# A change to a kernel

A Trainium2 kernel in raw Bass. Each change is traced through the code before it is run; then its result is given, and at the end why.

## The inputs

From the reference program:

~~~python
D_MODEL = 1024
BATCH = 1
SEQ = 256
DEPTH = 2
N_META = 16
N_EVEN = (DEPTH + 1) // 2
N_ODD = DEPTH // 2
EPS = 1e-6
CONV_CH = D_MODEL // 2
CONV_WIDTH = 31
SB_HEADS = 8
SB_HEAD_DIM = 64
SB_WIDTH = SB_HEADS * SB_HEAD_DIM
Q_BLOCK = 128
EVEN_IN = 2 * CONV_CH + 3 * SB_WIDTH
EVEN_MIX = CONV_CH + SB_WIDTH
LRU_WIDTH = 1408
LRU_BLOCKS = 16
LRU_BLOCK_DIM = LRU_WIDTH // LRU_BLOCKS
LRU_CONV_WIDTH = 4
LRU_C = 8.0
D_FF = 2688
N_EXPERTS = 8
TOP_K = 2
D_FF_EXPERT = 3584
kernel_name = 'hybrid_conv_stickbreak_rglru_moe'
_drawn_inputs = setup_inputs
def setup_inputs(seed: int = 0) -> dict:
    key = jax.random.key(seed)
    ks = list(jax.random.split(key, 40))
    D = D_MODEL
    PE, PO = N_EVEN, N_ODD
    def nrm(k, shape, scale):
        return scale * jax.random.normal(k, shape, jnp.float32)
    def gain(k, shape):
        return 1.0 + 0.05 * jax.random.normal(k, shape, jnp.float32)
    u = jax.random.uniform(ks[26], (PO, LRU_WIDTH), jnp.float32, 0.9, 0.999)
    p = u ** (1.0 / LRU_C)
    lru_lambda = jnp.log(p) - jnp.log1p(-p)
    return {
        'x': nrm(ks[0], (BATCH, SEQ, D), 1.0),
        'meta_tokens': nrm(ks[1], (N_META, D), 1.0),
        'mix_norm_even': gain(ks[2], (PE, D)),
        'w_in_even': nrm(ks[3], (PE, D, EVEN_IN), D ** -0.5),
        'conv_w': nrm(ks[4], (PE, CONV_WIDTH, CONV_CH), CONV_WIDTH ** -0.5),
        'conv_b': nrm(ks[5], (PE, CONV_CH), 0.01),
        'conv_ln_g': gain(ks[6], (PE, CONV_CH)),
        'conv_ln_b': nrm(ks[7], (PE, CONV_CH), 0.01),
        'q_norm_g': gain(ks[8], (PE, SB_HEAD_DIM)),
        'k_norm_g': gain(ks[9], (PE, SB_HEAD_DIM)),
        'w_out_even': nrm(ks[10], (PE, EVEN_MIX, D), EVEN_MIX ** -0.5),
        'ffn_norm_even': gain(ks[11], (PE, D)),
        'ffn_w_gate': nrm(ks[12], (PE, D, D_FF), D ** -0.5),
        'ffn_w_up': nrm(ks[13], (PE, D, D_FF), D ** -0.5),
        'ffn_w_down': nrm(ks[14], (PE, D_FF, D), D_FF ** -0.5),
        'mix_norm_odd': gain(ks[15], (PO, D)),
        'w_in_odd': nrm(ks[16], (PO, D, 2 * LRU_WIDTH), D ** -0.5),
        'lru_conv_w': nrm(ks[17], (PO, LRU_CONV_WIDTH, LRU_WIDTH), LRU_CONV_WIDTH ** -0.5),
        'lru_conv_b': nrm(ks[18], (PO, LRU_WIDTH), 0.01),
        'gate_r_w': nrm(ks[19], (PO, LRU_BLOCKS, LRU_BLOCK_DIM, LRU_BLOCK_DIM), LRU_BLOCK_DIM ** -0.5),
        'gate_r_b': nrm(ks[20], (PO, LRU_WIDTH), 0.01),
        'gate_i_w': nrm(ks[21], (PO, LRU_BLOCKS, LRU_BLOCK_DIM, LRU_BLOCK_DIM), LRU_BLOCK_DIM ** -0.5),
        'gate_i_b': nrm(ks[22], (PO, LRU_WIDTH), 0.01),
        'lru_lambda': lru_lambda,
        'w_out_odd': nrm(ks[23], (PO, LRU_WIDTH, D), LRU_WIDTH ** -0.5),
        'ffn_norm_odd': gain(ks[24], (PO, D)),
        'router_w': nrm(ks[25], (PO, D, N_EXPERTS), D ** -0.5),
        'moe_w_gate': nrm(ks[27], (PO, N_EXPERTS, D, D_FF_EXPERT), D ** -0.5),
        'moe_w_up': nrm(ks[28], (PO, N_EXPERTS, D, D_FF_EXPERT), D ** -0.5),
        'moe_w_down': nrm(ks[29], (PO, N_EXPERTS, D_FF_EXPERT, D), D_FF_EXPERT ** -0.5),
    }
def setup_inputs(seed=0):
    import zlib
    import numpy as np
    out = dict(_drawn_inputs(seed))
    spreads = {}
    factors = {'conv_ln_b': 3.759, 'q_norm_g': 2.806, 'gate_r_b': 31.391, 'gate_i_b': 8.0}
    for name, (base, spread) in spreads.items():
        noise = np.random.default_rng([zlib.crc32(name.encode()), seed]).standard_normal(out[name].shape)
        drawn = base * np.exp(spread * noise) if base else spread * noise
        out[name] = __import__('jax').numpy.asarray(drawn.astype(out[name].dtype))
    for name, factor in factors.items():
        out[name] = (out[name] * factor).astype(out[name].dtype)
    return out
~~~

## The kernel

This version passes the check below. Parts that the changes do not touch are left out, as marked.

~~~python
import numpy as np
import concourse.bass as bass
from concourse import mybir
from contextlib import ExitStack
F32 = mybir.dt.float32
F32R = mybir.dt.float32r
I32 = mybir.dt.int32
ALU = mybir.AluOpType
ACT = mybir.ActivationFunctionType
AX = mybir.AxisListType
D = 1024
SEQ = 256
META = 16
T = SEQ + META
KD = D // 128
EPS = 1e-6
CONV_CH = 512
CONV_W = 31
HEADS = 8
HD = 64
CT = CONV_CH // 128
# ... lines 22 to 35 left out
VEC = {}
# ... lines 37 to 42 left out
NVEC = _at
QSTART = (0, 128, 256)
# ... lines 45 to 55 left out
NCON = _at
RANK_OF_ITEM = (0, 4, 1, 5, 2, 6, 3, 7)
LARGE = 4
def shape_constants():
    c = np.zeros((128, NCON), np.float32)
    p = np.arange(128)[:, None]
    m = np.arange(128)[None, :]
    def put(name, a):
        c[:, CON[name][0]:CON[name][0] + CON[name][1]] = a
    put("ident", p == m)
    put("headblk", p // HD == m // HD)
    put("tri_ge", p >= m)
    put("tri_lt", p < m)
    put("iota", m)
    mask = np.zeros((128, NS), np.float32)
    for ch in range(3):
        key = KSTART[ch] + p
        query = np.arange(QSTART[ch], T)[None, :]
        mask[:, QOFF[ch]:QOFF[ch] + QCOUNT[ch]] = (key < query) & (key >= 128 * ch)
    put("mask", mask)
    put("negmask", -mask)
    e = np.arange(NE)
    put("tie", (e[None, :] < e[:, None]).reshape(1, -1))
    put("erow", e[None, :])
    put("first", 1000.0 * (e[None, :] == 0))
    put("turn_of", np.repeat(np.array(RANK_OF_ITEM[1:]), NE)[None, :])
    return c
# ... lines 83 to 85 left out
BAND_TILES = [(m, g, i) for ms in BAND_UNITS for m in ms for g in range(2) for i in band_inputs(m)]
def unit_table():
    units = []
    for c in range(2):
        units.append(("w_in_even", 256 * c, KD, 256))
        units.append(("w_in_even", CONV_CH + 256 * c, KD, 256))
    for c in range(4):
# ... lines 93 to 98 stand in the diff
        w = min(256, D_FF - 256 * c)
        units.append(("ffn_w_gate", 256 * c, KD, w))
        units.append(("ffn_w_up", 256 * c, KD, w))
    for c in range(4):
        for k0 in range(0, KF, 8):
            units.append(("ffn_w_down", (256 * c, k0), min(8, KF - k0), 256))
    for c in range((KL + 1) // 2):
        for base in (LRU, 0):
            units.append(("w_in_odd", base + 256 * c, KD, min(256, LRU - 256 * c)))
    at = 0
    for ms in BAND_UNITS:
        n = sum(2 * len(band_inputs(m)) for m in ms)
        units.append(("band", at, n, 128))
        at += n
    for k0 in range(0, KL, 2):
# ... lines 114 to 130 stand in the diff
WIDTH = 2048
PER_ITEM = 3 * sum(WIDTHS) * D // (128 * WIDTH)
assert PER_ITEM % MOE_RAW == 0 and PER_ITEM % HI == 0
# ... lines 134 to 139 left out
assert [m for ms in RECUR_AT.values() for m in ms] == list(range(KL))
# ... lines 141 to 154 left out
def trunk_kernel(nc, a, out):
    base = [(nc.sbuf_base + 63) // 64 * 64]
    ctx = ExitStack()
    def sb(name, shape, dt=F32):
        n = 4
        for s in shape[1:]:
            n *= s
        t = nc.alloc_sbuf_tensor_at(name, shape, dt, offset=base[0])
        base[0] += (n + 31) // 32 * 32
        return t
    with ctx:
# ... lines 166 to 168 left out
        whi = [sb(f"whi{i}", [128, WIDTH], F32R) for i in range(HI)]
        con = sb("con", [128, NCON])
        vec = sb("vec", [128, NVEC])
# ... lines 172 to 181 left out
        mix_hi = sb("mix_hi", [128, KD, T], F32R)
        mix_lo = sb("mix_lo", [128, KD, T], F32R)
        qf = sb("qf", [128, CT, T])
        kf = sb("kf", [128, CT, T])
        vf = sb("vf", [128, 3, 512])
# ... lines 187 to 193 stand in the diff
        ww = sb("ww", [128, 2, 2, NS])
        e_end = base[0]
# ... lines 196 to 226 left out
        gain = sb("gain", [128, D])
# ... lines 228 to 277 left out
        P = ctx.enter_context(nc.psum_tensor("P", [128, 8, 512], F32))
# ... lines 279 to 281 left out
        def v(name, i=0, n=1):
            o = VEC[name][0] + i
            return vec[:, o:o + n]
        def sem(name):
            return ctx.enter_context(nc.semaphore(name))
# ... lines 287 to 295 left out
        lo_ready = sem("lo_ready")
        unit_used = sem("unit_used")
        sq_ready, ss_ready, root_ready, nf_ready, nhi_ready, norm_ready = (
            sem(n) for n in ("sq_ready", "ss_ready", "root_ready", "nf_ready", "nhi_ready", "norm_ready"))
        dve_step = sem("dve_step")
        act_step = sem("act_step")
# ... lines 302 to 309 stand in the diff
        qk_ss, qk_root, qk_normed = (sem(n) for n in ("qk_ss", "qk_root", "qk_normed"))
        z_done, zm_ready, ln_ready, l_ready, r_done, wz_ready, wexp_ready, w_ready, pv_done = (
            sem(n) for n in ("z_done", "zm_ready", "ln_ready", "l_ready", "r_done", "wz_ready", "wexp_ready",
                             "w_ready", "pv_done"))
        attn_hi, attn_lo = sem("attn_hi"), sem("attn_lo")
# ... lines 315 to 339 left out
        view = {"w_in_even": km(a["w_in_even"][0]), "w_v": km(a["w_in_even"][0])[:, :, 2 * CONV_CH + 1024:EVEN_IN],
                "w_out_even": km(a["w_out_even"][0]), "ffn_w_gate": km(a["ffn_w_gate"][0]),
                "ffn_w_up": km(a["ffn_w_up"][0]), "ffn_w_down": km(a["ffn_w_down"][0]),
# ... lines 343 to 350 stand in the diff
                return view[name][:, at[1]:at[1] + k, at[0]:at[0] + w]
            return view[name][:, 0:k, at:at + w]
        def unit_width(u):
            return UNITS[u][2] * UNITS[u][3]
# ... lines 355 to 360 left out
        def lo(u):
            return raw_lo[u % RAW][:, :]
# ... lines 363 to 378 left out
        def _(sp):
# ... lines 380 to 382 left out
            sp.dma_start(vec[:, :], a["vec"]).then_inc(params_in, 16)
            for u in range(U_MOE):
                if u == 2:
                    sp.dma_start(con[:, :], a["con"]).then_inc(con_in, 16)
                if u >= RAW:
                    sp.wait_ge(unit_used, u - RAW + 1)
# ... lines 389 to 391 left out
            sp.wait_ge(unit_used, U_BAND)
            sp.dma_start(gain[:, :], a["gain"].to_broadcast([128, D])).then_inc(gain_in, 16)
# ... lines 394 to 397 left out
            def load_expert(i, e, first=False):
                def load(k, src, kk):
                    if first and k < 6:
                        sp.wait_ge(y_ready, KL)
                    elif first and k < MOE_RAW - 1:
                        sp.wait_ge(unit_used, U_MOE + (k - 6) - RAW + 1)
                    elif first and k == MOE_RAW - 1:
                        sp.wait_ge(unit_used, U_MOE)
                    else:
                        sp.wait_ge(unit_used, nth(i, PER_ITEM, U_MOE + k - MOE_RAW + 1))
# ... lines 408 to 436 left out
        @block.gpsimd
        def _(pool):
# ... lines 439 to 458 stand in the diff
                m0, n = ms[0], len(ms)
                pool.wait_ge(xb_lo_ready, len(BAND_UNITS))
                if j >= 1:
                    pool.wait_ge(xi_ready, j)
                pool.tensor_tensor(xbf[:, 0:n], xb_hi[:, m0:m0 + n].bitcast(F32), xb_lo[:, m0:m0 + n].bitcast(F32),
                                   ALU.add).then_inc(xi_sum, 1)
# ... lines 465 to 468 left out
        def _(act):
# ... lines 470 to 474 left out
            def split_hi(u):
                act.wait_ge(raw_full[u % RAW], 16 * (u // RAW + 1))
                if u >= HI:
                    act.wait_ge(unit_used, u - HI + 1)
                w = unit_width(u)
                act.activation(whi[u % HI][:, 0:w], raw[u % RAW][:, 0:w], ACT.Copy).then_inc(hi_ready, 1)
            def inverse_root(dst, total, n, ready):
                step(act.activation(dst, total, ACT.Ln, scale=1.0 / n, bias=eps[:, 0:1]))
                act.activation(dst, dst, ACT.Exp, scale=-0.5).then_inc(ready, 1)
# ... lines 484 to 487 left out
            def norm_high(n):
                act.wait_ge(ss_ready, n + 1)
                inverse_root(rs[:, 0], P[:, 7, 0:T], D, root_ready)
# ... lines 491 to 510 stand in the diff
                    if u == 3:
                        act.wait_ge(uin_ready, 1)
# ... lines 513 to 519 stand in the diff
                        act.activation(dst[:, c:c + 2], P[:, pair(u):pair(u) + 2, 0:T], ACT.Copy).then_inc(qk_copied, 1)
                        c = 2 * (u - U_Q)
                        act.activation(scr[:, c:c + 2, :], P[:, pair(u):pair(u) + 2, 0:T], ACT.Square)\
                            .then_inc(qk_squared, 1)
                    if u == U_V + 1:
                        act.wait_ge(unit_used, u + 1)
                        act.activation(vf[:, 0:2], P[:, 4:6, :], ACT.Copy)
                        act.activation(vf[:, 2], P[:, 0, :], ACT.Copy).then_inc(v_copied, 1)
                    if u >= U_K:
                        n = u - U_K
                        act.wait_ge(qk_ss, n + 1)
                        if n >= 1:
                            act.wait_ge(qk_normed, 2 * n)
# ... lines 533 to 540 stand in the diff
                    if u == U_OUT_E:
                        act.preload_act_table_set("natural_log_exp_and_others")
                    square_pair(1, u - U_OUT_E)
                    if u == U_FFN1 - 1:
                        norm_high(1)
                elif U_FFN1 <= u < U_FFN2 and (u - U_FFN1) % 2 == 1:
                    j = (u - U_FFN1) // 2
                    n = min(2, KF - 2 * j)
                    act.wait_ge(unit_used, u)
# ... lines 550 to 553 left out
                    act.activation(hid_hi[:, 2 * j:2 * j + n], fh[:, 0:n], ACT.Copy).then_inc(ffn_hi, 1)
                elif U_FFN2 <= u < U_IN_O and (u - U_FFN2) % 3 == 2:
# ... lines 556 to 558 left out
                    if u == U_IN_O - 1:
                        norm_high(2)
                        step(act.activation(sp_t[:, 0], v("lam", 0, KL), ACT.Abs))
                        act.activation(sp_t[:, 0], sp_t[:, 0], ACT.Exp, scale=-1.0).then_inc(lam_exp, 1)
                elif U_IN_O <= u < U_BAND:
# ... lines 564 to 570 left out
                    if (u - U_IN_O) % 2 == 0:
                        act.wait_ge(xb_ready, (j + 1) * LRU_CONV * 2 if n == 2 else KL * LRU_CONV)
                        act.activation(xb_hi[:, 2 * j:2 * j + n], xbf[:, 0:n], ACT.Copy).then_inc(xb_hi_ready, 1)
                    else:
                        act.wait_ge(unit_used, u + 1)
                        act.activation(gg[:, 2 * j:2 * j + n], P[:, pair(u):pair(u) + n, 0:SEQ], ACT.Gelu_apprx_tanh)\
                            .then_inc(gelu_ready, 1)
                elif U_BAND <= u < U_OUT_O:
                    j = u - U_BAND
                    act.wait_ge(unit_used, u + 1)
# ... lines 581 to 597 left out
            def attention():
                def log_part(p):
# ... lines 600 to 603 left out
                    step(act.activation(lx[:, b], zm[:, b], ACT.Abs))
                    step(act.activation(lx[:, b], lx[:, b], ACT.Exp, scale=-1.0))
# ... lines 606 to 617 stand in the diff
                            act.activation(scr[:, c], cacc[:, c], ACT.Square).then_inc(xsq_ready, 1)
                    act.wait_ge(wz_ready, p + 1)
# ... lines 620 to 622 left out
                    if p + 2 < HEADS // 2:
# ... lines 624 to 628 left out
                for c in range(CT):
# ... lines 630 to 633 left out
                    act.activation(mix_hi[:, c], uin[:, c], ACT.Copy).then_inc(ln_hi, 1)
                high(HEADS // 2 - 1)
            def decays(j0, j1):
                act.wait_ge(tanh_ready, j1)
                for j in range(j0, j1):
                    for m in BAND_UNITS[j]:
                        act.activation(rg[:, m], rg[:, m], ACT.Exp, scale=c8n[:, m:m + 1]).then_inc(decay_ready, 1)
# ... lines 641 to 643 left out
            def y_high(m):
                act.wait_ge(y_ready, m + 1)
                act.activation(xb_hi[:, m, 0:SEQ], tt[:, m, META:T], ACT.Copy).then_inc(y_hi_ready, 1)
# ... lines 647 to 650 left out
                    act.wait_ge(h_in[c // 2], 16)
                square_pair(0, c)
# ... lines 653 to 659 stand in the diff
            def split_item_hi(i, k):
                u = U_MOE + k
                act.wait_ge(moe_full[k % MOE_RAW], nth(i, 16 * (PER_ITEM // MOE_RAW), 16 * (k // MOE_RAW + 1)))
                act.wait_ge(unit_used, nth(i, PER_ITEM, u - HI + 1))
                act.activation(whi[u % HI][:, :], moe_raw[k % MOE_RAW][:, :], ACT.Copy).then_inc(hi_ready, 1)
            split_item_hi(0, 0)
            split_item_hi(0, 1)
            act.wait_ge(unit_used, U_MOE)
# ... lines 668 to 675 left out
            for c in range(2):
                act.activation(ex[:, c], lg[:, c], ACT.Exp, bias=st[:, 8 + c:9 + c]).then_inc(lexp_ready, 1)
            split_item_hi(0, 3)
            def xe_high(n, small):
# ... lines 680 to 682 left out
                act.activation(xe_hi[:, :, 0:w], x[:, :, 0:w], ACT.Copy).then_inc(xe_hi_ready, 1)
            xe_high(0, False)
            def finish(i):
                act.wait_ge(unit_used, nth(i, PER_ITEM, U_MOE + PER_ITEM))
                act.activation(ys[:, :].rearrange("p (b n) -> p b n", b=2), P[:, 4:6, :], ACT.Copy).then_inc(ys_ready, 1)
            def used(i, k):
                act.wait_ge(unit_used, nth(i, PER_ITEM, U_MOE + k + 1))
            def turn_high(i, s):
                act.wait_ge(turned, nth(i, STEPS, s + 1))
                act.activation(ht_hi[:, 0:WIDTHS[s]], turn_banks(s), ACT.Copy).then_inc(ht_hi_ready, 1)
            def sel_turned(i):
                act.wait_ge(selt_done, nth(i, 1, 1))
                act.activation(sel_t[:, :], P[:, 7, 0:2 * CHUNK], ACT.Copy).then_inc(selt_ready, 1)
# ... lines 696 to 719 left out
            def folded_high(i, s):
                act.wait_ge(h_ready, nth(i, STEPS, s + 1))
                n = WIDTHS[s] // 128
                act.activation(ht_hi[:, 0:128 * n].rearrange("p (j t) -> p j t", j=n)[:, :, 0:SMALL],
                               h_t_f[:, 0:SMALL * n].rearrange("p (j t) -> p j t", j=n), ACT.Copy).then_inc(ht_hi_ready, 1)
            def small(i, b):
                for k in range(PER_ITEM):
# ... lines 727 to 730 left out
                    for s in range(STEPS):
                        n = WIDTHS[s] // 128
                        if done == u_unit(s) - 1:
                            used(i, done)
                            act.wait_ge(turned, nth(i, STEPS, s))
                            act.activation(by_partition(silu, n), in_order(wide(0, s), n), ACT.Copy).then_inc(g_copied, 1)
# ... lines 737 to 740 left out
                        if done == u_unit(s) + n_units(s) - 1:
                            used(i, done)
                            act.wait_ge(turned, nth(i, STEPS, s))
                            act.activation(by_partition(hb, n), in_order(wide(2, s), n), ACT.Copy).then_inc(u_copied, 1)
# ... lines 745 to 761 left out
        def _(dve):
# ... lines 763 to 767 left out
            def split_lo(u):
                dve.wait_ge(hi_ready, u + 1)
                w = unit_width(u)
                dve.tensor_tensor(lo(u)[:, 0:w], raw[u % RAW][:, 0:w], whi[u % HI][:, 0:w].bitcast(F32),
                                  ALU.subtract).then_inc(lo_ready, 1)
            def inverse(dst, src, n, ready, at):
                dve.tensor_scalar(dst, src, 1.0 / n, EPS, ALU.mult, ALU.add).then_inc(ready, 1)
                dve.wait_ge(ready, at + 1)
                dve.reciprocal(dst, dst).then_inc(ready, 1)
            def norm_low(n):
                g = ("mix_norm_even", "ffn_norm_even", "mix_norm_odd")[n]
                dve.wait_ge(root_ready, n + 1)
                for c in range(5):
# ... lines 781 to 784 left out
                    if c >= 1:
                        p = slice(2 * c - 2, 2 * c)
                        dve.wait_ge(nf_ready, KD * n + 2 * c)
                        dve.wait_ge(nhi_ready, 4 * n + c)
                        dve.tensor_tensor(hn_lo[:, p], scr[:, p], hn_hi[:, p].bitcast(F32), ALU.subtract)\
# ... lines 790 to 806 stand in the diff
                    dve.wait_ge(sig_ready, c + 1)
                    dve.tensor_tensor(uin[:, 2 * c:2 * c + 2], P[:, pair(u - 1):pair(u - 1) + 2, 0:T], sg[:, :, :],
# ... lines 809 to 815 stand in the diff
                    if u == U_V + 1:
                        attention()
                elif U_OUT_E <= u < U_FFN1:
                    m = 2 * (u - U_OUT_E)
                    dve.wait_ge(unit_used, u + 1)
                    dve.tensor_tensor(h[:, m:m + 2], P[:, pair(u):pair(u) + 2, 0:T], h[:, m:m + 2], ALU.add)\
                        .then_inc(added_e, 1)
                    if u == U_FFN1 - 1:
                        dve.wait_ge(added_e, 4)
                        norm_low(1)
                elif U_FFN1 <= u < U_FFN2 and (u - U_FFN1) % 2 == 1:
                    j = (u - U_FFN1) // 2
                    n = min(2, KF - 2 * j)
                    dve.wait_ge(unit_used, u + 1)
# ... lines 830 to 836 left out
                    dve.tensor_tensor(hid_lo[:, 2 * j:2 * j + n], fh[:, 0:n],
                                      hid_hi[:, 2 * j:2 * j + n].bitcast(F32), ALU.subtract).then_inc(ffn_lo, 1)
                elif U_FFN2 <= u < U_IN_O and (u - U_FFN2) % 3 == 2:
                    c = (u - U_FFN2) // 3
                    b = 2 * (c % 3)
                    dve.wait_ge(unit_used, u + 1)
# ... lines 843 to 852 left out
            def qk_norm(n):
                x, g = (qf, "q_g") if n < 2 else (kf, "k_g")
                dve.wait_ge(qk_root, n + 1)
# ... lines 856 to 859 left out
            def attention():
# ... lines 861 to 870 left out
                def log_not(p):
# ... lines 872 to 876 left out
                    step(dve.scalar_tensor_tensor(out=ll[:, b], in0=zm[:, b], scalar=0.0, in1=lx[:, b],
                                                  op0=ALU.max, op1=ALU.add))
# ... lines 879 to 886 stand in the diff
                masked(0)
                masked(1)
                conv(CONV_PER_PAIR)
                log_not(0)
                for p in range(HEADS // 2):
                    if p + 1 < HEADS // 2:
                        log_not(p + 1)
                    if p < HEADS // 2 - 1:
# ... lines 895 to 900 stand in the diff
                        masked(p + 2)
                    if p >= 1:
                        attn_low(p - 1)
                dve.wait_ge(var_root, 1)
                dve.wait_ge(xc_ready, CT)
                for c in range(CT + 1):
                    if c < CT:
                        dve.tensor_tensor(cacc[:, c], cacc[:, c], rs[:, 0], ALU.mult).then_inc(ln_scaled, 1)
                    if c >= 1:
                        dve.wait_ge(ln_hi, c)
                        dve.tensor_tensor(mix_lo[:, c - 1], uin[:, c - 1], mix_hi[:, c - 1].bitcast(F32),
                                          ALU.subtract).then_inc(ln_lo, 1)
# ... lines 913 to 919 stand in the diff
                dve.wait_ge(lam_exp, 1)
                step(dve.tensor_scalar(s, x, 2.0, None, ALU.add))
# ... lines 922 to 925 left out
                step(dve.tensor_scalar(q, s2, 1.0 / 21, 1.0 / 19, ALU.mult, ALU.add))
# ... lines 927 to 937 left out
            def lru_conv(u):
                j = (u - U_IN_O) // 2
                n = min(2, KL - 2 * j)
                dve.wait_ge(unit_used, u + 1)
# ... lines 942 to 957 left out
                dve.tensor_tensor(xb_lo[:, 2 * j:2 * j + n], xbf[:, 0:n], xb_hi[:, 2 * j:2 * j + n].bitcast(F32),
                                  ALU.subtract).then_inc(xb_lo_ready, 1)
            def recurrence(tiles):
                for m in tiles:
# ... lines 962 to 967 left out
                    step(dve.tensor_tensor_scan(tt[:, m], rg[:, m], ig[:, m], 0.0, ALU.mult, ALU.add))
# ... lines 969 to 974 left out
                    y_low(KL - 1)
            def y_low(m):
# ... lines 977 to 987 stand in the diff
            def split_item_lo(i, k):
                u = U_MOE + k
                dve.wait_ge(hi_ready, nth(i, PER_ITEM, u + 1))
                dve.tensor_tensor(moe_lo(k), moe_raw[k % MOE_RAW][:, :], whi[u % HI][:, :].bitcast(F32),
                                  ALU.subtract).then_inc(lo_ready, 1)
            split_item_lo(0, 0)
            dve.wait_ge(unit_used, U_MOE)
            dve.wait_ge(h_tok_ready, 2)
            for c in range(2):
                dve.tensor_tensor(acc[:, c].rearrange("p (b n) -> p b n", b=2), P[:, 4 + 2 * c:6 + 2 * c, :],
                                  h_tok[:, c].rearrange("p (b n) -> p b n", b=2), ALU.add).then_inc(h2_ready, 1)
# ... lines 999 to 1105 left out
            def xe_low(n, small):
                dve.wait_ge(xe_hi_ready, nth(n, 1, 1))
                x = P[:, 6:8, :].rearrange("p b (k t) -> p (b k) t", t=CHUNK)
                if small:
                    dve.tensor_tensor(xe_hi[:, :, SMALL:CHUNK], x[:, :, SMALL:CHUNK], xe_hi[:, :, 0:SMALL].bitcast(F32),
                                      ALU.subtract).then_inc(xe_ready, 1)
                else:
                    dve.tensor_tensor(xe_lo[:, :, :], x, xe_hi[:, :, :].bitcast(F32), ALU.subtract).then_inc(xe_ready, 1)
# ... lines 1114 to 1118 left out
            def finish_add(i):
                for n in range(4):
# ... lines 1121 to 1123 left out
                    dve.scalar_tensor_tensor(out=part, in0=P[:, scatter_bank(n), :],
                                             scalar=item_gate[:, c, bass.ds(nth(i, 1, 0), 1)], in1=part,
                                             op0=ALU.mult, op1=ALU.add).then_inc(acc_added, 1)
# ... lines 1127 to 1133 left out
            def large(i, first, next_small):
                for k in range(PER_ITEM):
# ... lines 1136 to 1150 left out
                    for s in range(STEPS):
                        if s >= 1 and done == u_unit(s) - 1:
                            turn_low(i, s - 1)
                        if done == u_unit(s) + n_units(s) - 1:
                            dve.wait_ge(unit_used, nth(i, PER_ITEM, U_MOE + done + 1))
# ... lines 1156 to 1170 left out
            def folded_low(i, s):
# ... lines 1172 to 1175 left out
                dve.tensor_tensor(pair_of[:, :, SMALL:2 * SMALL], h_t_f[:, 0:SMALL * n].rearrange("p (j t) -> p j t", j=n),
                                  pair_of[:, :, 0:SMALL].bitcast(F32), ALU.subtract).then_inc(ht_ready, 1)
# ... lines 1178 to 1206 left out
        def _(pe):
            def three(dst, w_hi, w_lo, x_hi, x_lo, start, stop, weights_move=False):
                for n, (w, x) in enumerate(((w_hi, x_hi), (w_hi, x_lo), (w_lo, x_hi))):
                    lhs, rhs = (x, w) if weights_move else (w, x)
                    last = pe.matmul(dst, lhs, rhs, start=start and n == 0, stop=stop and n == 2)
                return last
            def features(u, x_hi, x_lo, bank, k0=0, start=True, stop=True, cols=slice(0, T), norm=None):
                k, w = UNITS[u][2], UNITS[u][3]
                pe.wait_ge(lo_ready, u + 1)
                n = cols.stop - cols.start
                for m in range(w // 128):
                    for kk in range(k):
                        at = kk * w + m * 128
# ... lines 1220 to 1224 left out
                last.then_inc(unit_used, 1)
# ... lines 1226 to 1231 left out
            def head_sums(n):
# ... lines 1233 to 1235 left out
                else:
                    pe.wait_ge(qk_root, n)
# ... lines 1238 to 1254 left out
            for u in (U_V, U_V + 1):
                pe.wait_ge(lo_ready, u + 1)
# ... lines 1257 to 1263 left out
                last.then_inc(unit_used, 1)
# ... lines 1265 to 1267 left out
            def scores(p):
# ... lines 1269 to 1271 left out
                for hd in range(2):
                    r = slice(HD * hd, HD * hd + HD)
                    for c in range(3):
                        last = pe.matmul(P[:, 2 * (p % 2) + hd, QOFF[c]:QOFF[c] + QCOUNT[c]],
# ... lines 1276 to 1281 stand in the diff
                    pe.wait_ge(wz_ready, p)
                for hd in range(2):
                    for c in range(3):
                        for o in range(c, 3):
                            skip = QSTART[o] - QSTART[c]
                            last = pe.matmul(P[:, 4 + hd, QOFF[c] + skip:QOFF[c] + QCOUNT[c]],
                                             cst("tri_ge") if o == c else ones[:, :],
                                             ll[:, p % 2, hd, QOFF[o]:QOFF[o] + QCOUNT[o]], start=o == c, stop=o == 2)
# ... lines 1290 to 1307 stand in the diff
            def conv_variance():
                for c in range(CT):
                    pe.wait_ge(xsq_ready, c + 1)
                    last = pe.matmul(P[:, 1, 0:T], ones[:, :], scr[:, c], start=c == 0, stop=c == CT - 1)
# ... lines 1312 to 1317 stand in the diff
                if p == HEADS // 2 - 1:
# ... lines 1319 to 1324 stand in the diff
                    values(p - 1)
            pe.wait_ge(ln_lo, CT)
            pe.wait_ge(attn_lo, CT)
            for u in range(U_OUT_E, U_FFN1):
                if u == U_OUT_E + 3:
                    pe.wait_ge(added_e, 1)
                features(u, mix_hi, mix_lo, pair(u))
                if u > U_OUT_E:
                    norm_sums(1, u - U_OUT_E - 1)
            norm_sums(1, 3)
            for u in range(U_FFN1, U_FFN2):
                j = (u - U_FFN1) // 2
                if u - 3 >= U_FFN1:
                    pe.wait_ge(ffn_h, (u - 3 - U_FFN1) // 2 + 1)
# ... lines 1339 to 1371 left out
            for u in range(U_BAND, U_OUT_O):
                j = u - U_BAND
                pe.wait_ge(xb_lo_ready, 2 if j == 0 else (KL + 1) // 2)
                pe.wait_ge(lo_ready, u + 1)
                if j >= 2:
                    pe.wait_ge(gates_ready, j - 1)
                at = 0
# ... lines 1379 to 1386 left out
                last.then_inc(unit_used, 1)
            pe.wait_ge(gates_ready, len(BAND_UNITS) - 1)
            for u in range(U_OUT_O, U_MOE):
                pe.wait_ge(lo_ready, u + 1)
                for kk in range(UNITS[u][2]):
                    m = 2 * (u - U_OUT_O) + kk
                    pe.wait_ge(y_lo_ready, m + 1)
                    for c in range(2):
                        for half in range(2):
                            at = D * kk + 512 * half
# ... lines 1397 to 1399 left out
                last.then_inc(unit_used, 1)
# ... lines 1401 to 1429 left out
            def taken(i, k):
                pe.wait_ge(lo_ready, nth(i, PER_ITEM, U_MOE + k + 1))
# ... lines 1432 to 1445 left out
            def large_in(i, unit, s, bank):
                kk_n = KD // n_units(s)
                for q in range(n_units(s)):
# ... lines 1449 to 1455 left out
                    last.then_inc(unit_used, 1)
# ... lines 1457 to 1466 left out
            def large_down(i, s):
                pe.wait_ge(ht_ready, nth(i, STEPS, s + 1))
                for q in range(n_units(s)):
# ... lines 1470 to 1478 left out
                    last.then_inc(unit_used, 1)
# ... lines 1480 to 1501 left out
            def small_in(i, unit, s, bank, between=None):
                kk_n = KD // n_units(s)
                for q in range(n_units(s)):
# ... lines 1505 to 1512 left out
                    last.then_inc(unit_used, 1)
# ... lines 1514 to 1525 left out
            def small_down(i, s):
                pe.wait_ge(ht_ready, nth(i, STEPS, s + 1))
                for q in range(n_units(s)):
# ... lines 1529 to 1535 left out
                    last.then_inc(unit_used, 1)
# ... lines 1537 to 1570 left out
def kernel(**inputs):
# ... lines 1572 to 1575 left out
    vecs = np.zeros((128, NVEC), np.float32)
    def put(name, value):
        at, n = VEC[name]
# ... lines 1579 to 1583 left out
    put("conv_b", _tiles(x["conv_b"][0]))
# ... lines 1585 to 1593 left out
    put("router", x["router_w"][0].reshape(KD, 128, NE).transpose(1, 0, 2).reshape(128, -1))
    band = np.zeros((128, len(BAND_TILES) * 128), np.float32)
    full = []
    for name in ("gate_r_w", "gate_i_w"):
        w = np.zeros((LRU, LRU), np.float32)
        for b in range(LRU // LRU_BLOCK):
            s = slice(LRU_BLOCK * b, LRU_BLOCK * (b + 1))
            w[s, s] = x[name][0, b]
# ... lines 1602 to 1609 stand in the diff
    nc = _bacc.Bacc("TRN2", target_bir_lowering=False, num_devices=1, dynamic_dma_scratch_size=2048)
    a = {name: nc.dram_tensor(f"in_{name}", arr.shape, mybir.dt.from_np(arr.dtype), kind="ExternalInput").ap()
# ... lines 1612 to 1616 left out
~~~

## The check

Each version is built for the chip and then run in the instruction-level simulator with its race detector on. The run must end, and the outputs must be finite and agree with the reference within bounds. A version can fail by a data race, a semaphore race, a deadlock, NaN or inf, wrong values, a read of memory that it has not written, or a refusal by the build. The simulator fills memory that was never written with NaN and refuses most reads of bytes that still belong to an earlier tile.

## Change 1, to the kernel above

~~~diff
--- before.py
+++ after.py
@@ -93,6 +93,8 @@
         units.append(("w_in_even", 2 * CONV_CH + 256 * c, KD, 256))
     units.append(("w_v", 0, KD // 2, 512))
     units.append(("w_v", KD // 2, KD // 2, 512))
+    for at in range(0, CONV_W, 16):
+        units.append(("diag", at, min(16, CONV_W - at), 128))
     for c in range(4):
         units.append(("w_out_even", 256 * c, KD, 256))
     for c in range((KF + 1) // 2):
@@ -114,17 +116,17 @@
         units.append(("w_out_odd", k0, min(2, KL - k0), D))
     return units
 UNITS = unit_table()
-U_CONV, U_Q, U_K, U_V, U_OUT_E = 0, 4, 6, 8, 10
-U_FFN1 = 14
+U_CONV, U_Q, U_K, U_V, U_DIAG, U_OUT_E = 0, 4, 6, 8, 10, 12
+U_FFN1 = U_OUT_E + 4
 U_FFN2 = U_FFN1 + 2 * ((KF + 1) // 2)
 U_IN_O = U_FFN2 + 12
 U_BAND = U_IN_O + 2 * ((KL + 1) // 2)
 U_OUT_O = U_BAND + len(BAND_UNITS)
 U_MOE = U_OUT_O + (KL + 1) // 2
 assert U_MOE == len(UNITS)
-PRODUCTS_PER_UNIT, CONV_PER_UNIT = 7, 7
-PRODUCTS_PER_PAIR, CONV_PER_PAIR = 12, 8
-PROD = 4
+CONV_PE = CT - 1
+CONV_PER_UNIT, CONV_PER_PAIR = 9, 10
+PAD = CONV_W - 1
 RAW = 7
 MOE_RAW = 14
 HI = 6
@@ -187,7 +189,8 @@
         uin = sb("uin", [128, CT, T])
         cacc = sb("cacc", [128, CT, T])
         sg = sb("sg", [128, 2, T])
-        prod = sb("prod", [128, PROD, T])
+        upad_hi = sb("upad_hi", [128, PAD + T], F32R)
+        upad_lo = sb("upad_lo", [128, PAD + T], F32R)
         zm = sb("zm", [128, 2, 2, NS])
         lx = sb("lx", [128, 2, 2, NS])
         ll = sb("ll", [128, 2, 2, NS])
@@ -302,8 +305,8 @@
         sig_ready = sem("sig_ready")
         uin_ready = sem("uin_ready")
         conv_step = sem("conv_step")
-        prod_ready = sem("prod_ready")
-        pool_conv = sem("pool_conv")
+        pad_set, upad_hi_ready, upad_lo_ready, conv_done, conv_copied = (
+            sem(n) for n in ("pad_set", "upad_hi_ready", "upad_lo_ready", "conv_done", "conv_copied"))
         qk_copied = sem("qk_copied")
         qk_squared = sem("qk_squared")
         v_copied = sem("v_copied")
@@ -343,8 +346,8 @@
                 "w_in_odd": km(a["w_in_odd"][0]), "w_out_odd": km(a["w_out_odd"][0])}
         def unit_source(u):
             name, at, k, w = UNITS[u]
-            if name == "band":
-                return a["band"][:, at * 128:(at + k) * 128].rearrange("p (k m) -> p k m", m=128)
+            if name in ("band", "diag"):
+                return a[name][:, at * 128:(at + k) * 128].rearrange("p (k m) -> p k m", m=128)
             if name in ("w_v", "w_out_odd"):
                 return view[name][:, at:at + k, :]
             if name == "ffn_w_down":
@@ -439,20 +442,7 @@
             pool.memset(ones[:, :], 1.0).then_inc(ones_set, 1)
             pool.memset(eps[:, :], EPS).then_inc(ones_set, 1)
             pool.wait_ge(con_in, 16)
-            def sums(x0, x1):
-                for x in range(x0, x1):
-                    n, c = x // 2 + 1, 2 + x % 2
-                    pool.wait_ge(prod_ready, x + 3)
-                    if x >= 2:
-                        pool.wait_ge(pool_conv, x - 1)
-                    pool.tensor_tensor(cacc[:, c, n:T], cacc[:, c, n:T], prod[:, x % PROD, 0:T - n], ALU.add)\
-                        .then_inc(pool_conv, 1)
-            made = [min(PRODUCTS_PER_UNIT * (U_OUT_E - U_Q) + PRODUCTS_PER_PAIR * p, 2 * CONV_W) - 2
-                    for p in range(HEADS // 2)] + [2 * (CONV_W - 1)]
-            assert made[-2] == made[-1]
-            sums(0, made[0])
             for p in range(HEADS // 2):
-                sums(made[p], made[p + 1])
                 pool.wait_ge(wexp_ready, p + 1)
                 pool.tensor_tensor(ww[:, p % 2], ww[:, p % 2], both(cst("mask")), ALU.mult).then_inc(w_ready, 1)
             for j, ms in enumerate(BAND_UNITS):
@@ -491,20 +481,6 @@
                 for c in range(4):
                     act.wait_ge(nf_ready, KD * n + 2 * c + 2)
                     act.activation(hn_hi[:, 2 * c:2 * c + 2], scr[:, 2 * c:2 * c + 2], ACT.Copy).then_inc(nhi_ready, 1)
-            products_at = [0]
-            def products(n):
-                for x in range(products_at[0], min(products_at[0] + n, 2 * CONV_W)):
-                    s, c = x // 2, 2 + x % 2
-                    w = v("conv_w", (CONV_W - 1 - s) * CT + c)
-                    if s == 0:
-                        act.activation(cacc[:, c], uin[:, c], ACT.Identity, scale=w, bias=v("conv_b", c))\
-                            .then_inc(prod_ready, 1)
-                    else:
-                        if x - 2 >= PROD:
-                            act.wait_ge(pool_conv, x - 2 - PROD + 1)
-                        act.activation(prod[:, (x - 2) % PROD, 0:T - s], uin[:, c, 0:T - s], ACT.Copy, scale=w)\
-                            .then_inc(prod_ready, 1)
-                products_at[0] = min(products_at[0] + n, 2 * CONV_W)
             def after(u):
                 if u in (1, 3):
                     act.wait_ge(unit_used, u + 1)
@@ -513,7 +489,7 @@
                     act.activation(sg[:, :, :], P[:, pair(u):pair(u) + 2, 0:T], ACT.Sigmoid).then_inc(sig_ready, 1)
                     if u == 3:
                         act.preload_act_table_set("natural_log_exp_and_others")
-                elif U_Q <= u < U_OUT_E:
+                elif U_Q <= u < U_DIAG:
                     if u < U_V:
                         dst, c = (qf if u < U_K else kf), 2 * ((u - U_Q) % 2)
                         act.wait_ge(unit_used, u + 1)
@@ -533,8 +509,8 @@
                         inverse_root(rs[:, :, :], P[:, 6:8, 0:T], HD, qk_root)
                     if u == U_Q:
                         act.wait_ge(uin_ready, 2)
+                        act.activation(upad_hi[:, PAD:PAD + T], uin[:, CONV_PE], ACT.Copy).then_inc(upad_hi_ready, 1)
                         act.wait_ge(params_in, 16)
-                    products(PRODUCTS_PER_UNIT)
                     if u == U_V + 1:
                         attention()
                 elif U_OUT_E <= u < U_FFN1:
@@ -606,12 +582,18 @@
                     act.activation(lx[:, b], lx[:, b], ACT.Ln, bias=1.0).then_inc(ln_ready, 1)
                 def high(p):
                     act.wait_ge(pv_done, p + 1)
-                    act.activation(mix_hi[:, CT + p], P[:, 6 + p % 2, 0:T], ACT.Copy).then_inc(attn_hi, 1)
+                    act.activation(mix_hi[:, CT + p], P[:, 6, 0:T], ACT.Copy).then_inc(attn_hi, 1)
                 log_part(0)
                 log_part(1)
                 for p in range(HEADS // 2):
-                    if p < HEADS // 2 - 1:
-                        products(PRODUCTS_PER_PAIR)
+                    if p == 0:
+                        split_hi(U_OUT_E)
+                    elif p == 1:
+                        act.wait_ge(conv_done, 1)
+                        act.activation(cacc[:, CONV_PE], P[:, 7, 0:T], ACT.Identity, bias=v("conv_b", CONV_PE))\
+                            .then_inc(conv_copied, 1)
+                    elif p == 2:
+                        split_hi(U_OUT_E + 1)
                     else:
                         for c in range(CT):
                             act.wait_ge(xc_ready, c + 1)
@@ -653,7 +635,7 @@
             split_hi(0)
             norm_high(0)
             for u in range(U_MOE):
-                if u >= 1:
+                if u >= 1 and u not in (U_OUT_E, U_OUT_E + 1):
                     split_hi(u)
                 if u >= 2:
                     after(u - 2)
@@ -790,17 +772,17 @@
                             .then_inc(norm_ready, 1)
             conv_at = [0]
             def conv(n):
-                for x in range(conv_at[0], min(conv_at[0] + n, 2 * CONV_W)):
-                    s, c = x // 2, x % 2
+                for x in range(conv_at[0], min(conv_at[0] + n, CONV_PE * CONV_W)):
+                    s, c = x // CONV_PE, x % CONV_PE
                     w = v("conv_w", (CONV_W - 1 - s) * CT + c)
                     if s == 0:
                         dve.tensor_scalar(cacc[:, c], uin[:, c], w, v("conv_b", c), ALU.mult, ALU.add)\
                             .then_inc(conv_step, 1)
                     else:
-                        dve.wait_ge(conv_step, x - 1)
+                        dve.wait_ge(conv_step, x - CONV_PE + 1)
                         dve.scalar_tensor_tensor(out=cacc[:, c, s:T], in0=uin[:, c, 0:T - s], scalar=w,
                                                  in1=cacc[:, c, s:T], op0=ALU.mult, op1=ALU.add).then_inc(conv_step, 1)
-                conv_at[0] = min(conv_at[0] + n, 2 * CONV_W)
+                conv_at[0] = min(conv_at[0] + n, CONV_PE * CONV_W)
             def after(u):
                 if u in (1, 3):
                     c = u // 2
@@ -809,7 +791,11 @@
                                       ALU.mult).then_inc(uin_ready, 1)
                     if u == 3:
                         dve.wait_ge(uin_ready, 2)
-                elif U_Q <= u < U_OUT_E:
+                elif U_Q <= u < U_DIAG:
+                    if u == U_Q:
+                        dve.wait_ge(upad_hi_ready, 1)
+                        dve.tensor_tensor(upad_lo[:, PAD:PAD + T], uin[:, CONV_PE], upad_hi[:, PAD:PAD + T].bitcast(F32),
+                                          ALU.subtract).then_inc(upad_lo_ready, 1)
                     if u >= U_K:
                         qk_norm(u - U_K)
                     conv(CONV_PER_UNIT)
@@ -879,8 +865,8 @@
                     dve.tensor_tensor(ll[:, b], ll[:, b], both(cst("negmask")), ALU.mult).then_inc(l_ready, 1)
                 def centre():
                     dve.wait_ge(mean_done, 1)
-                    dve.wait_ge(conv_step, 2 * CONV_W)
-                    dve.wait_ge(pool_conv, 2 * (CONV_W - 1))
+                    dve.wait_ge(conv_step, CONV_PE * CONV_W)
+                    dve.wait_ge(conv_copied, 1)
                     for c in range(CT):
                         dve.scalar_tensor_tensor(out=cacc[:, c], in0=P[:, 0, 0:T], scalar=-1.0 / CONV_CH,
                                                  in1=cacc[:, c], op0=ALU.mult, op1=ALU.add).then_inc(xc_ready, 1)
@@ -895,6 +881,8 @@
                         conv(CONV_PER_PAIR)
                     else:
                         centre()
+                    if p in (0, 2):
+                        split_lo(U_OUT_E + p // 2)
                     dve.wait_ge(r_done, p + 1)
                     dve.tensor_tensor(zm[:, p % 2], P[:, 4:6, 0:NS], zm[:, p % 2], ALU.add).then_inc(wz_ready, 1)
                     if p + 2 < HEADS // 2:
@@ -913,7 +901,7 @@
                 attn_low(HEADS // 2 - 1)
             def attn_low(j):
                 dve.wait_ge(attn_hi, j + 1)
-                dve.tensor_tensor(mix_lo[:, CT + j], P[:, 6 + j % 2, 0:T], mix_hi[:, CT + j].bitcast(F32),
+                dve.tensor_tensor(mix_lo[:, CT + j], P[:, 6, 0:T], mix_hi[:, CT + j].bitcast(F32),
                                   ALU.subtract).then_inc(attn_lo, 1)
             def decay_rates():
                 x, s, s2, q = (sp_t[:, n] for n in range(4))
@@ -977,11 +965,13 @@
                 dve.wait_ge(y_hi_ready, m + 1)
                 dve.tensor_tensor(xb_lo[:, m, 0:SEQ], tt[:, m, META:T], xb_hi[:, m, 0:SEQ].bitcast(F32),
                                   ALU.subtract).then_inc(y_lo_ready, 1)
+            dve.memset(upad_hi[:, 0:PAD].bitcast(F32), 0.0).then_inc(pad_set, 1)
+            dve.memset(upad_lo[:, 0:PAD].bitcast(F32), 0.0).then_inc(pad_set, 1)
             dve.wait_ge(params_in, 16)
             split_lo(0)
             norm_low(0)
             for u in range(U_MOE):
-                if u >= 1:
+                if u >= 1 and u not in (U_OUT_E, U_OUT_E + 1):
                     split_lo(u)
                 if u >= 2:
                     after(u - 2)
@@ -1276,6 +1266,20 @@
                                          kf[r, p, KSTART[c]:KSTART[c] + 128], qf[r, p, QSTART[c]:T],
                                          start=True, stop=True)
                 last.then_inc(z_done, 1)
+            def taps(u):
+                if u == U_DIAG:
+                    pe.wait_ge(pad_set, 2)
+                    pe.wait_ge(upad_lo_ready, 1)
+                    pe.wait_ge(qk_root, 4)
+                pe.wait_ge(lo_ready, u + 1)
+                at, n, w = UNITS[u][1:]
+                for j in range(n):
+                    x = slice(PAD - at - j, PAD - at - j + T)
+                    last = three(P[:, 7, 0:T], whi[u % HI][:, w * j:w * j + w], lo(u)[:, w * j:w * j + w],
+                                 upad_hi[:, x], upad_lo[:, x], at + j == 0, at + j == CONV_W - 1)
+                last.then_inc(unit_used, 1)
+                if u == U_OUT_E - 1:
+                    pe.nop().then_inc(conv_done, 1)
             def later(p):
                 pe.wait_ge(l_ready, p + 1)
                 if p >= 1:
@@ -1290,18 +1294,18 @@
                 last.then_inc(r_done, 1)
             def values(p):
                 pe.wait_ge(w_ready, p + 1)
-                if p >= 2:
-                    pe.wait_ge(attn_lo, p - 1)
+                if p >= 1:
+                    pe.wait_ge(attn_lo, p)
                 for hd in range(2):
                     r = slice(HD * hd, HD * hd + HD)
                     for c in range(3):
-                        last = pe.matmul(P[r, 6 + p % 2, QSTART[c]:T], vf[:, c, HD * (2 * p + hd):HD * (2 * p + hd + 1)],
+                        last = pe.matmul(P[r, 6, QSTART[c]:T], vf[:, c, HD * (2 * p + hd):HD * (2 * p + hd + 1)],
                                          ww[:, p % 2, hd, QOFF[c]:QOFF[c] + QCOUNT[c]], start=c == 0, stop=c == 2)
                 last.then_inc(pv_done, 1)
             def conv_mean():
                 pe.wait_ge(zm_ready, HEADS // 2 - 1)
-                pe.wait_ge(conv_step, 2 * CONV_W)
-                pe.wait_ge(pool_conv, 2 * (CONV_W - 1))
+                pe.wait_ge(conv_step, CONV_PE * CONV_W)
+                pe.wait_ge(conv_copied, 1)
                 for c in range(CT):
                     last = pe.matmul(P[:, 0, 0:T], ones[:, :], cacc[:, c], start=c == 0, stop=c == CT - 1)
                 last.then_inc(mean_done, 1)
@@ -1312,6 +1316,7 @@
                 last.then_inc(var_done, 1)
             scores(0)
             scores(1)
+            taps(U_DIAG)
             for p in range(HEADS // 2 + 1):
                 if p + 2 < HEADS // 2:
                     scores(p + 2)
@@ -1319,6 +1324,8 @@
                     conv_mean()
                 if p < HEADS // 2:
                     later(p)
+                if p == 0:
+                    taps(U_DIAG + 1)
                 if p == HEADS // 2 - 1:
                     conv_variance()
                 if p >= 1:
@@ -1602,8 +1609,11 @@
         full.append(w)
     for n, (m, g, i) in enumerate(BAND_TILES):
         band[:, 128 * n:128 * n + 128] = full[g][128 * i:128 * i + 128, 128 * m:128 * m + 128]
+    diag = np.zeros((128, CONV_W, 128), np.float32)
+    for tap in range(CONV_W):
+        np.fill_diagonal(diag[:, tap], x["conv_w"][0, CONV_W - 1 - tap, 128 * CONV_PE:128 * CONV_PE + 128])
     arrays = {"h_t": np.ascontiguousarray(tokens.T.reshape(KD, 128, T).transpose(1, 0, 2).reshape(128, KD * T)),
-              "con": shape_constants(), "vec": vecs, "band": band, "gain": x["ffn_norm_odd"]}
+              "con": shape_constants(), "vec": vecs, "band": band, "diag": diag.reshape(128, -1), "gain": x["ffn_norm_odd"]}
     for name in ("w_in_even", "w_out_even", "ffn_w_gate", "ffn_w_up", "ffn_w_down", "w_in_odd", "w_out_odd",
                  "moe_w_gate", "moe_w_up", "moe_w_down"):
         arrays[name] = np.ascontiguousarray(x[name])
~~~

### Trace

1. The hunks, in order.
- `unit_table`: two "diag" units, taps 0..15 and 16..30, width 128.
- Constants: `U_DIAG`=10, `U_OUT_E`=12, `U_FFN1`=16, `CONV_PE`=3, `PAD`=30, conv quotas 9 and 10.
- SBUF: `prod` replaced by `upad_hi`, `upad_lo`, each [128, 302] F32R.
- Semaphores: `prod_ready` and `pool_conv` go; `pad_set`, `upad_hi_ready`, `upad_lo_ready`, `conv_done`, `conv_copied` come.
- `unit_source` serves "diag".
- Pool `sums` removed; ACT `products` removed.
- ACT `after`: range ends at `U_DIAG`; writes `upad_hi`.
- ACT attention: `high` reads bank 6 only; `split_hi(12)`, `split_hi(13)` move inside; a copy of bank 7 into `cacc[:, 3]`.
- ACT and DVE main loops skip units 12 and 13.
- DVE `conv` covers three channels; `upad_lo` written; `centre` waits changed; `split_lo(12)`, `split_lo(13)` inside attention; `attn_low` reads bank 6; two memsets.
- PE: `taps` into bank 7, `values` into bank 6, `conv_mean` waits, two `taps` calls.
- Host: `diag` array.

2. Unit shapes. Unit 10 has k=16, w=128, so `unit_width` is 2048, equal to `WIDTH`. Unit 11 has k=15, 1920. `unit_source(11)` reads columns 2048..3968 of `diag`, which is 31·128 = 3968 wide. Both fit. SBUF: `prod` took 4·272·4 = 4352 bytes; the two pads take 1216 each after rounding, so use falls.

3. Is `hi_ready` still in unit order? ACT runs `split_hi(10)` at u=10, then `after(8)`; `split_hi(11)` at u=11, then `after(9)`, which calls `attention()`. Inside, p=0 splits 12 and p=2 splits 13. The loop then skips 12 and 13 and calls `after(10)`, `after(11)`, which match no branch. Unit 14 follows. The order 10, 11, 12, 13, 14 holds, and DVE mirrors it for `lo_ready`. `split_hi(12)` waits `unit_used` >= 7, `split_hi(13)` >= 8, both met before attention. SP loads unit 12 after `unit_used` >= 6. No cycle there.

4. `unit_used` order on PE: units up to 9, `scores(0)`, `scores(1)`, `taps(10)` gives 11, `taps(11)` gives 12, then `features(12)` gives 13. The count still equals unit plus one.

5. DVE `conv` count. `after(4..9)` gives 6·9 = 54; the first `conv(CONV_PER_PAIR)` brings 64; p=0, 1, 2 bring 74, 84, 93 (capped at 3·31 = 93). `centre` at p=3 waits `conv_step` >= 93, which is reached. For x=3 (s=1, c=0) the wait is `conv_step` >= 1, the writer x=0. For x=50 it is 48, the writer x=47. For x=92 it is 90, the writer x=89. Each read of `cacc[:, c]` follows its last writer.

6. Channel 2 of `uin` is now read by DVE `conv` from `after(4)`. `dve.wait_ge(uin_ready, 2)` at u=3 precedes it. ACT waits `uin_ready` >= 2 before copying `uin[:, 3]` into `upad_hi[:, 30:302]`. DVE waits `upad_hi_ready` before forming `upad_lo`. Columns 0..29 come from the memsets, and `taps(10)` waits `pad_set` >= 2 and `upad_lo_ready` >= 1. Every byte of both pads is written before PE reads it. The memsets write F32R tensors through an F32 view; the Trainium skill does not say whether the build accepts that for a matmul operand, so a refusal stays possible.

7. Tap arithmetic. With s = at + j, the slice is 30−s .. 302−s: 30..302 for s=0, 14..286 for s=16, 0..272 for s=30. Output column t reads `uin[t−s]`, zero for t<s. The host puts `conv_w[30−s]` on diagonal s, the same weight as DVE's `(CONV_W - 1 - s) * CT + c`. `start` falls only on s=0, `stop` on s=30. Between the two halves of the group other matmuls start in banks 0..1 and 4..5 and none in bank 7, so the written-bits of bank 7 survive. The values are right.

8. Bank 7 before `taps(10)`. ACT reads `P[:, 6:8, 0:T]` in `inverse_root` for n=0..3. The Ln is stepped and the Exp increments `qk_root`; `pe.wait_ge(qk_root, 4)` puts the first tap after the last read.

9. Bank 6 shared by all pairs. `values(1)` waits `attn_lo` >= 1. `attn_low(0)` waits `attn_hi` >= 1, so both readers of bank 6 are done and never overlap. Does this deadlock? PE runs `later(2)`, then `values(1)`. DVE issues `attn_low(0)` at the end of its p=1 trip, after `r_done` >= 2 from `later(1)`. `high(0)` needs `pv_done` >= 1 from `values(0)`, which precedes `values(1)` on PE. The call site of `high(p)` inside the ACT loop is left out; the printed waits form no cycle.

10. ACT at p=1 waits `conv_done`. PE reaches `taps(11)` after `later(0)`, which needs `l_ready` >= 1, hence `log_part(0)`, issued before the ACT loop. `taps(11)` needs `lo_ready` >= 12, given before DVE's attention. `scores(2)` precedes both and its waits are left out. No cycle shows.

11. What does `conv_done` certify? PE issues `last.then_inc(unit_used, 1)` on the final tap matmul, then `pe.nop().then_inc(conv_done, 1)`. The Trainium skill, page "PSUM — Partial Sum Buffer", names this sequence unsafe: a nop runs on the sequencer, which waits only for earlier instructions to be dispatched, so the increment can fire while the matmuls are in flight. `taps(11)` issues 15·3 = 45 matmuls of 272 columns into bank 7 ahead of the nop.

12. Does another wait order ACT's read `P[:, 7, 0:T]` after those matmuls? ACT's waits before it: `unit_used` >= 10 in `after(9)`, >= 7 in `split_hi(12)`, neither 12. In trip p=0 it waits `wz_ready` >= 1, which follows `r_done` >= 1 from `later(0)`, issued before `taps(11)`. `log_part(2)` follows `scores(2)`, also earlier on PE. `high(0)` would wait on `values(0)`, which comes after the taps, but its place is unprinted. With the final `high(HEADS // 2 - 1)` standing outside the loop and DVE's `attn_low(p - 1)` at the end of trip p, the printed lines place no `pv_done` wait before the top of trip 1. So the only printed guard is `conv_done`, which carries no completion. The ACT read of bank 7 and the PE writes to bank 7 are unordered.

13. Waits lost with the removed blocks. Pool lost `prod_ready` and `pool_conv`; its remaining `ww` product keeps `wexp_ready` and `con_in`. `centre` and `conv_mean` now wait `conv_copied`, incremented on the ACT copy itself, so `cacc[:, 3]` is ordered for both. `act.wait_ge(params_in, 16)` stays ahead of the `conv_b` bias read. ACT later writes `uin` after waits descending from `centre`, which follows all `conv` reads. Bank 7 is next written in the `w_out_even` phase, after `ln_lo`, downstream of `conv_copied`.

14. Weighing. Counts, indices and bank 6 close. The fault that remains is steps 11 and 12: a cross-engine PSUM read guarded by a nop's increment, missing its ordering on every schedule. A build refusal over the F32 memset of F32R memory, or over the nop, would come earlier but rests on no printed rule. A detector that treats the nop as ordered behind the matmuls would let the version pass. The forecast is a data race on bank 7 between `taps(11)` and the ACT copy into `cacc[:, 3]`.

Verdict before the run: it fails with a data race (chance of passing: 22 in 100).

### Result

The version failed with a data race.

~~~text
PsumBankConflict: PSUM bank conflict (core 0): Activation READ(P) and the earlier PE WRITE(P) both use PSUM bank 7, partitions 0-31, and nothing orders them: the earlier instruction is PE instruction #595 and engine Activation is only synchronized with PE instructions through #550.
Prior Instruction I-6041 :  PE Matmult out=[dt.float32@P_set+3584:[[4096, 128], [1, 272]]] in=[dt.float32r@upad_hi_86_set:[[302, 128], [1, 272]], dt.float32r@raw_lo4_60_set+1792:[[2048, 128], [1, 128]]] start_tensor_calc=False stop_tensor_calc=True tile_size=(128, 128) tile_position=(0, 0)  update:S[unit_used]++1
Current Instruction I-1659 : ACT Activation wait:S[conv_done]>=1 out=[dt.float32@cacc_84_set+816:[[1088, 128], [1, 272]]] in=[dt.float32@P_set+3584:[[4096, 128], [1, 272]], dt.float32@vec_70_set+151:[[314, 128], [1, 1]], 1, 0] func=ActivationFunctionType.Identity  update:S[conv_copied]++1
~~~

## Trying a fix

Steps 11 and 12 found this: `conv_done` comes from a nop, so Activation I-1659 is synchronized with PE only through #550, while tap matmult #595 (I-6041) writes bank 7. That matmult already increments `unit_used`; waiting there for `U_OUT_E` supplies real completion without another semaphore.

~~~diff
--- before.py
+++ after.py
@@ -306,6 +306,6 @@
         uin_ready = sem("uin_ready")
         conv_step = sem("conv_step")
-        pad_set, upad_hi_ready, upad_lo_ready, conv_done, conv_copied = (
-            sem(n) for n in ("pad_set", "upad_hi_ready", "upad_lo_ready", "conv_done", "conv_copied"))
+        pad_set, upad_hi_ready, upad_lo_ready, conv_copied = (
+            sem(n) for n in ("pad_set", "upad_hi_ready", "upad_lo_ready", "conv_copied"))
         qk_copied = sem("qk_copied")
         qk_squared = sem("qk_squared")
@@ -590,5 +590,5 @@
                         split_hi(U_OUT_E)
                     elif p == 1:
-                        act.wait_ge(conv_done, 1)
+                        act.wait_ge(unit_used, U_OUT_E)
                         act.activation(cacc[:, CONV_PE], P[:, 7, 0:T], ACT.Identity, bias=v("conv_b", CONV_PE))\
                             .then_inc(conv_copied, 1)
@@ -1279,6 +1279,4 @@
                                  upad_hi[:, x], upad_lo[:, x], at + j == 0, at + j == CONV_W - 1)
                 last.then_inc(unit_used, 1)
-                if u == U_OUT_E - 1:
-                    pe.nop().then_inc(conv_done, 1)
             def later(p):
                 pe.wait_ge(l_ready, p + 1)
~~~

The count reaches 12 only when the last tap of unit 11 completes, so bank 7 is settled before the ACT read. Later increments come from PE after the counted ones, and no new cycle arises, since the taps need nothing from this copy. The remaining risk is the shift of all later units by two: if `pair` rotates over three pairs, which is likely but unprinted, the fixed banks of the down projection may meet the last gate and up reads. Chance of passing: 62 in 100.

The patched version passed the check.

The pass confirms that the twelfth `unit_used` increment orders the ACT read behind the last tap matmul; the patched version was not run on a chip. The patch cures the fault and adds no more order than needed. It gives up the separate semaphore `conv_done`, and no overlap or other part of the change. No other printed signal rides on a nop. The forecast's worry about `pair` guessed at left-out lines, and the run reported no such fault.

## Why change 1 failed

The deciding rule comes from the Trainium skill, page "PSUM — Partial Sum Buffer": an increment attached to the producing engine instruction, or to a drain behind it, marks completion, while one on a trailing nop does not; and matmuls complete in program order. Before the change, the convolution sum of `cacc[:, 3]` never went through PSUM, and its `prod_ready` and `pool_conv` increments rode on the ACT and Pool instructions themselves.

A chip is exposed too (not run). ACT can read an unfinished sum, and that page says that two engines on one bank and quadrant at the same time raise `PSUM_COLLISION`, and that a colliding read can return wrong data.

The trace in hindsight. Steps 11 and 12 decided it, and they hold.

Step 12 rested on the left-out call site of `high(p)`; the failing run shows that no `pv_done` wait ordered the read behind the taps. Steps 9 and 10 rested on that call site and on the left-out waits of `scores`; the patched version's pass bears out that they close no cycle. Step 13 rested on unprinted writers of bank 7 and `uin`, and that pass reports no race there.

The runs settle the doubts of steps 6 and 14. The build accepted both the nop and the F32 memsets of `upad_hi` and `upad_lo`, and the detector gave the nop no ordering. The patched version keeps those memsets and the shared bank 6; their behaviour on a chip is not run.

To carry over. When a change adds a signal that lets another engine use an engine's result, check that the increment marks completion: it may ride on the last producing instruction, on a later matmul where matmuls produce the result, or on a drain, but not on a following nop with no wait for the result and no drain in between. If the producing instruction already increments a counter, check whether the reader can wait on that counter's value.
